# A change to a kernel

A Trainium2 kernel in raw Bass. Each change is traced through the code before it is run; then its result is given, and at the end why.

## The inputs

From the reference program:

~~~python
D_MODEL = 1024
BATCH = 1
SEQ = 256
DEPTH = 4
N_MIXERS = 3
HEAD_DIM = 64
PLE_DIM = 256
D_FF = 4 * D_MODEL
NORM_EPS = 1e-6
NEG_INF = -1e30
Q_BLOCK = 128
REL_BUCKETS = 32
REL_MAX_DIST = 128
REL_HEADS = D_MODEL // HEAD_DIM
DA_HEADS = D_MODEL // (2 * HEAD_DIM)
DA_IN = 3 * D_MODEL
NSA_HEADS = D_MODEL // HEAD_DIM
NSA_KV_GROUPS = 4
NSA_GROUP_SIZE = NSA_HEADS // NSA_KV_GROUPS
NSA_CMP_LEN = 32
NSA_CMP_STRIDE = 16
NSA_CMP_HIDDEN = 256
NSA_SEL_LEN = 64
NSA_TOP_N = 16
NSA_WINDOW = 512
NSA_Q_CHUNK = 64
NSA_FORCE_SCORE = 1e4
NSA_KV_DIM = NSA_KV_GROUPS * HEAD_DIM
NSA_IN = NSA_HEADS * HEAD_DIM + 6 * NSA_KV_DIM + 3 * NSA_HEADS
FOX_HEADS = D_MODEL // HEAD_DIM
FOX_IN = 3 * D_MODEL + FOX_HEADS
N_DA = (DEPTH + 2) // 3
N_NSA = (DEPTH + 1) // 3
N_FOX = DEPTH // 3
DEPTH_2 = 2
D_FF_2 = 2816
SSD_EXPAND = 2
SSD_D_INNER = SSD_EXPAND * D_MODEL
SSD_HEAD_DIM = 64
SSD_HEADS = SSD_D_INNER // SSD_HEAD_DIM
SSD_GROUPS = 4
SSD_HPG = SSD_HEADS // SSD_GROUPS
def setup_inputs(seed=0):
    out = dict(first_inputs(seed))
    for name, value in second_inputs(seed + 1).items():
        if name != "x":
            out[name + "_2"] = value
    return out
def setup_inputs(seed=0):
    import zlib
    import numpy as np
    out = dict(_drawn_inputs(seed))
    spreads = {}
    factors = {'da_subln': 2.905,
     'ln_ffn1_2': 8.0,
     'ln_mix_2': 7.162,
     'conv_b_2': 30.361,
     'd_skip_2': 28.112,
     'ssd_norm_2': 39.371,
     'q_lora_norm_2': 8.0,
     'kv_lora_norm_2': 8.0,
     'q_norm_2': 8.0,
     'k_norm_2': 8.0,
     'ln_ffn2_2': 8.0}
    for name, (base, spread) in spreads.items():
        noise = np.random.default_rng([zlib.crc32(name.encode()), seed]).standard_normal(out[name].shape)
        drawn = base * np.exp(spread * noise) if base else spread * noise
        out[name] = __import__('jax').numpy.asarray(drawn.astype(out[name].dtype))
    for name, factor in factors.items():
        out[name] = (out[name] * factor).astype(out[name].dtype)
    return out
~~~

## The kernel

This version passes the check below. Parts that the changes do not touch are left out, as marked.

~~~python
import math
from contextlib import ExitStack, contextmanager
import numpy as np
import concourse.bass as bass
from concourse import mybir
from concourse.alu_op_type import AluOpType as ALU
F32 = mybir.dt.float32
F32R = mybir.dt.float32r
I32 = mybir.dt.int32
ACT = mybir.ActivationFunctionType
AX = mybir.AxisListType
P = 128
D = 1024
S = 256
NT = S // P
# ... lines 16 to 32 left out
        self.eng, self.n, self.per, self.i, self.last = eng, {}, {}, None, None
        self.m = 0
    def adds(self, s, k=1):
        self.n[s] = self.n.get(s, 0) + k
        self.last = s
        return k
    def skip(self, s, k=1):
        self.n[s] = self.n.get(s, 0) + k
# ... lines 41 to 45 left out
    def next(self, s, k=1):
        self.skip(s, k)
        return self.sofar(s)
# ... lines 49 to 111 left out
def build(nc, d, out, stop=None):
    ctx = ExitStack()
    with ctx:
# ... lines 115 to 122 left out
        ah, al = ahl[:, :, 0, :], ahl[:, :, 1, :]
# ... lines 124 to 133 left out
        ps = ctx.enter_context(nc.psum_tensor("ps", [P, 8, 512], F32))
# ... lines 135 to 139 left out
        s_mm = sem("s_mm")
# ... lines 141 to 159 left out
        s_uh = sem("s_uh")
# ... lines 161 to 170 left out
        s_ol = sem("s_ol")
# ... lines 172 to 179 left out
        s_sg = sem("s_sg")
        s_x = sem("s_x")
# ... lines 182 to 229 left out
        s_dn = sem("s_dn")
# ... lines 231 to 293 left out
        sg = view(ar, 2048, [P, DC, S])
# ... lines 295 to 297 left out
        bank = lambda b: ps[:, b, :].rearrange("p (g t) -> p g t", g=2)
# ... lines 299 to 303 left out
        def load(E, parts, size, least=P * 8):
# ... lines 305 to 309 left out
            for dst, src in parts:
# ... lines 311 to 326 left out
        def act_hi_half(E, part):
            n, half = E.m, S * DC // 2
            E.eng.wait_ge(*((s_raw[n], landed[n]) if part else (s_rawh[n], 16)))
            c = slice(half * part, half * part + half)
# ... lines 331 to 333 left out
        def dve_lo_half(E, part):
            n, half = E.m, S * DC // 2
            E.eng.wait_ge(*((s_hi, n + 1) if part else (s_h0, n + 1)))
            c = slice(half * part, half * part + half)
# ... lines 338 to 340 left out
        def sp_wide(E, w, cols, kc=DC):
# ... lines 342 to 363 left out
        def sp_glu(E, w13, w2, between=None):
# ... lines 365 to 393 left out
        def pe_block(E, cols, kc):
            n = E.m
            E.m += 1
            E.eng.wait_ge(s_lo, n + 1)
            return n, wv(wh, n % NS, cols, kc), wv(wl, n % NS, cols, kc)
        def ends(E, n, last, s):
            last.then_inc(s, E.adds(s))
            read[n] = (s, E.n[s])
        def mm3(o, wa, wb, xa, xb, start, stop):
            nc.tensor.matmul(o, wa, xa, start=start, stop=False)
            nc.tensor.matmul(o, wa, xb, start=False, stop=False)
            return nc.tensor.matmul(o, wb, xa, start=False, stop=stop)
        def pe_T(E, xa, xb, b0, s, cols=S, kc=DC, k0=0, first=True, final=True, width=S, between=None):
            n, a, b = pe_block(E, cols, kc)
            nm = cols // P
            for m in range(nm):
                o = ps[:, b0 + m // 2, (m % 2) * S:(m % 2) * S + width]
                c = slice(m * P, (m + 1) * P)
                for k in range(kc):
                    last = mm3(o, a[:, k, c], b[:, k, c], xa[:, k0 + k], xb[:, k0 + k], first and k == 0 and m % 2 == 0, final and k == kc - 1 and m % 2 == 1)
                if m == nm - 1:
                    ends(E, n, last, s)
# ... lines 416 to 419 left out
        def pe_freeing(E, b0, s):
            n, a, b = pe_block(E, S, DC)
            for k in range(DC):
                for m in range(2):
                    c = slice(m * P, (m + 1) * P)
                    last = mm3(bank(b0)[:, m, :], a[:, k, c], b[:, k, c], ah[:, k], al[:, k], k == 0 and m == 0, k == DC - 1 and m == 1)
                if k < DC - 1:
                    last.then_inc(s_fr, E.adds(s_fr))
            ends(E, n, last, s)
        def pe_wide(E, b0, s, between=None, at=DC - 1):
            n, a, b = pe_block(E, S, DC)
            for m in range(2):
                c, o = slice(m * P, (m + 1) * P), ps[:, b0 + m, :]
# ... lines 433 to 438 left out
                def lows():
                    for k in range(DC):
                        nc.tensor.matmul(o[:, 0:S], b[:, k, c], ah[:, k], start=m == 1 and k == 0, stop=m == 0 and k == DC - 1, skip_group_check=True)
# ... lines 442 to 444 left out
                if m:
                    ends(E, n, both(), s)
# ... lines 447 to 452 left out
        def pe_pair(E, b0, s, after=None, xa=ah, xb=al, first=True, final=True, s2=None, high=True, highs=DC):
            n0, a0, l0 = pe_block(E, S, DC)
            n1, a1, l1 = pe_block(E, S, DC)
            four = [(j, m, n, a, b) for j, n, a, b in ((0, n0, a0, l0), (1, n1, a1, l1)) for m in range(2)]
            for k in range(DC):
                if k or not high:
                    E.eng.wait_ge(s_ol, E.next(s_ol))
                    for j, m, n, a, b in four:
                        c = slice(m * P, (m + 1) * P)
                        last = mm3(bank(b0 + j)[:, m, :], a[:, k, c], b[:, k, c], xa[:, k], xb[:, k],
                                   first and k == 0 and m == 0, final and k == DC - 1 and m == 1)
                        if k == DC - 1 and m:
                            ends(E, n, last, s2 if j and s2 is not None else s)
                else:
                    E.eng.wait_ge(s_oh, E.sofar(s_oh) + 1)
                    for j, m, n, a, b in four:
                        c = slice(m * P, (m + 1) * P)
                        nc.tensor.matmul(bank(b0 + j)[:, m, :], a[:, 0, c], xa[:, 0], start=first and m == 0, stop=False)
                        nc.tensor.matmul(bank(b0 + j)[:, m, :], b[:, 0, c], xa[:, 0], start=False, stop=False)
                    E.eng.wait_ge(s_ol, E.next(s_ol))
# ... lines 473 to 477 left out
        def pe_rows(E, xa, xb, out, s, cols=512, kcs=(4, 4)):
            k0 = 0
            for i, kc in enumerate(kcs):
                n, a, b = pe_block(E, cols, kc)
                final = i == len(kcs) - 1
                for q in range(NT):
                    for k in range(kc):
                        t = slice(q * P, (q + 1) * P)
                        last = mm3(out(q), xa[:, k0 + k, t], xb[:, k0 + k, t], a[:, k, :], b[:, k, :], k0 + k == 0, final and k == kc - 1)
                    if final and q < NT - 1:
                        last.then_inc(s, E.adds(s))
                ends(E, n, last, s if final else s_wd)
                k0 += kc
# ... lines 491 to 495 left out
        def pe_sums(E, pair, pairs, b, at=0):
# ... lines 497 to 526 left out
        def pe_added_sums(E, b, s=s_qv):
# ... lines 528 to 531 left out
        def act_square(E, pair, src, s=s_sq):
# ... lines 533 to 548 left out
        def act_normed(E, nch, b, oh, mid=0, hi=0):
# ... lines 550 to 557 left out
        def dve_normed(E, src, gcol, nch, b, oh, ol, mid=0, lo=0):
# ... lines 559 to 562 left out
            def low(c):
                E.eng.wait_ge(s_oh, E.next(s_oh))
                nc.vector.tensor_tensor(ol[:, c, :], tn[:, c, :], oh[:, c, :].bitcast(F32), ALU.subtract).then_inc(s_ol, E.adds(s_ol))
# ... lines 566 to 573 left out
        def act_scaled(E, gcol, squares=True, his=(), chunks=range(DC), freed=False):
            for c in chunks:
# ... lines 576 to 581 left out
                if gcol is None:
                    nc.scalar.activation(ah[:, c, :], xT[:, c, :], ACT.Copy).then_inc(s_oh, E.adds(s_oh))
                else:
                    nc.scalar.activation(ah[:, c, :], xT[:, c, :], ACT.Copy, scale=gcol(c)).then_inc(s_oh, E.adds(s_oh))
                if squares and c % 2:
                    act_square(E, c // 2, xT[:, c - 1:c + 1, :], s_qd)
        def dve_scaled(E, gcol, c):
            E.eng.wait_ge(s_oh, E.next(s_oh))
            if gcol is None:
                nc.vector.tensor_tensor(al[:, c, :], xT[:, c, :], ah[:, c, :].bitcast(F32), ALU.subtract).then_inc(s_ol, E.adds(s_ol))
            else:
                nc.vector.scalar_tensor_tensor(out=al[:, c, :], in0=xT[:, c, :], scalar=gcol(c), in1=ah[:, c, :].bitcast(F32),
                                               op0=ALU.mult, op1=ALU.subtract).then_inc(s_ol, E.adds(s_ol))
# ... lines 595 to 628 left out
                    E.eng.wait_ge(s_pt0, E.next(s_pt0))
                    nc.vector.tensor_copy(pTl, bank(1)).then_inc(s_ptl, E.adds(s_ptl))
            for q in range(NT):
                E.eng.wait_ge(s_yd, E.next(s_yd))
                nc.vector.reciprocal(r2[:, q:q + 1], std[:, q:q + 1]).then_inc(s_yk, E.adds(s_yk))
                E.eng.wait_ge(s_yk, E.sofar(s_yk))
                for h in range(q, 2):
                    nc.vector.tensor_scalar(orow[:, q, 512 * h:512 * h + 512], ps[:, 4 + 2 * q + h, :], r2[:, q:q + 1], None, ALU.mult).then_inc(s_ywd, E.adds(s_ywd))
            for c in range(DC):
                if c % 2 == 0:
                    E.eng.wait_ge(s_yt, E.next(s_yt))
                nc.vector.scalar_tensor_tensor(out=xT[:, c, :], in0=ps[:, 6 + c % 4 // 2, (c % 2) * S:(c % 2) * S + S], scalar=post(c), in1=xT[:, c, :],
                                               op0=ALU.mult, op1=ALU.add).then_inc(s_x, E.adds(s_x))
                if c:
                    dve_scaled(E, gcol, c - 1)
            dve_scaled(E, gcol, DC - 1)
            if squares:
                dve_last_squares(E)
            dve_lo(E)
        def pe_row_chunks(E, b):
            for c in (2 * b, 2 * b + 1):
                for q in range(NT):
                    o = ps[:, 6 + b % 2, (c % 2) * S + q * P:(c % 2) * S + (q + 1) * P]
                    last = nc.tensor.transpose(o, orow[:, q, c * P:(c + 1) * P], ident[:, :])
            last.then_inc(s_yt, E.adds(s_yt))
        def pe_rows_turned(E):
            E.eng.wait_ge(s_ywa, E.next(s_ywa))
            E.eng.wait_ge(s_ywd, E.next(s_ywd, 3))
            for b in range(2):
                pe_row_chunks(E, b)
# ... lines 659 to 682 stand in the diff
                            w = slice(512 * h, 512 * h + 512)
                            last = mm3(ps[:, 4 + 2 * q + h, :], ah[:, 2 * u + k, t], al[:, 2 * u + k, t], a[:, k, w], b[:, k, w],
                                       u == 0 and k == 0, u == 3 and k == 1)
                        if u == 3 and (q, h) != (1, 1):
                            last.then_inc(s_mm, E.adds(s_mm))
                ends(E, blk, last, s_mm if u == 3 else s_wd)
                if u == 0 and late is not None:
                    late()
                if u == 1:
                    pe_p_rows(E)
        yps = ps[:, 4:8, :].rearrange("p b (g t) -> p (b g) t", g=2)
        N_MLP = F_MLP // S
        N_GLU = F_GLU // S
        def pe_down(E, u, n, s, after=None):
            E.eng.wait_ge(s_hl, E.next(s_hl))
            blk, a, b = pe_block(E, D, 2)
            for m in range(DC):
                for k in range(2):
                    c = slice(m * P, (m + 1) * P)
                    last = mm3(yps[:, m, :], a[:, k, c], b[:, k, c], hh[:, u % 4, k], hl[:, u % 4, k],
                               u == 0 and k == 0 and m % 2 == 0, u == n - 1 and k == 1 and m % 2 == 1)
                if m == DC - 1:
                    ends(E, blk, last, s if u == n - 1 else s_wd)
                elif u == n - 1 and m % 2:
                    last.then_inc(s, E.adds(s))
                if u == n - 1 and after is not None:
                    after(m)
        def pe_down_rows(E, u, n, s, ring=4, glu=False):
            if glu:
                E.eng.wait_ge(s_hh, E.next(s_hh, 2))
            else:
                E.eng.wait_ge(s_hl, E.next(s_hl))
            blk, a, b = pe_block(E, D, 2)
            for q in range(NT):
                t = slice(q * P, (q + 1) * P)
                for h in range(2):
                    o, w = ps[:, 4 + 2 * q + h, :], slice(512 * h, 512 * h + 512)
# ... lines 720 to 726 left out
                    else:
                        for k in range(2):
                            last = mm3(o, hh[:, u % ring, k, t], hl[:, u % ring, k, t], a[:, k, w], b[:, k, w],
# ... lines 730 to 732 left out
            ends(E, blk, last, s if u == n - 1 else s_wd)
# ... lines 734 to 797 left out
        def pe_p_rows(E):
            n, a, b = pe_block(E, S, NT)
# ... lines 800 to 803 left out
            ends(E, n, last, s_pt0)
        def pe_embed(E, s, mid=None):
            n, a, b = pe_block(E, 512, 2)
            for m in range(4):
                if m == 3:
                    pe_rows_turned(E)
                c = slice(m * P, (m + 1) * P)
                for k in range(2):
                    last = mm3(bank(2 + m // 2)[:, m % 2, :], a[:, k, c], b[:, k, c], pT[:, k], pTl[:, k], k == 0, k == 1)
                if m == 1 and mid is not None:
                    last.then_inc(mid, E.adds(mid))
            ends(E, n, last, s)
        def pe_ple(E):
            pe_embed(E, s_md, s_md)
            pe_pair(E, 4, s_mm, lambda k: pe_rows_later(E, k))
            E.skip(s_sg, 4)
            pe_T(E, ah, al, 6, s_mm)
            pe_freeing(E, 7, s_mm)
        def act_ple(E, gcol):
            act_hi(E)
            def gate(j):
                E.eng.wait_ge(s_mm, E.next(s_mm))
                nc.scalar.activation(sg[:, 2 * j:2 * j + 2, :], bank(4 + j), ACT.Tanh, scale=0.5).then_inc(s_sg, E.adds(s_sg))
# ... lines 827 to 837 left out
        def dve_ple(E, gcol, squares):
            E.skip(s_emv)
            dve_lo(E)
            def add(j):
                w = sg[:, 2 * j:2 * j + 2, :]
# ... lines 843 to 846 left out
                E.eng.wait_ge(s_sg, E.next(s_sg))
# ... lines 848 to 883 left out
        def dve_fin(E):
            E.eng.wait_ge(s_xt, 4)
            for q, h, _ in ROWS:
                f = fin[:, q, 512 * h:512 * h + 512]
                E.eng.wait_ge(s_dn, E.next(s_dn))
# ... lines 889 to 895 left out
        def pe_glu(E, s_up, final=False, high=True):
            base, tgs, hs0 = E.n.get(s_hr, 0), E.n.get(s_tg, 0), E.n.get(s_hs, 0)
            def h(u, between=None):
                if u >= 2:
                    E.eng.wait_ge(s_hs, hs0 + 2 * u - 3)
                pe_wide(E, 2, s_md, between)
                if u >= 2:
                    E.eng.wait_ge(s_hs, hs0 + 2 * u - 2)
                else:
                    E.eng.wait_ge(s_tg, tgs + 1)
                    E.eng.wait_ge(s_hr, base + 1)
                pe_wide(E, 0, s_md)
            def spread():
                pe_spread(E, 7, s_rs)
                if final:
                    pe_x_rows(E, 3)
            pe_pair(E, 0, s_md, high=high)
            pe_added_sums(E, 7, s_qr)
            if final:
                for i in range(3):
                    pe_x_rows(E, i)
            h(1, spread)
            E.eng.wait_ge(s_st, E.next(s_st))
            if final:
                E.eng.wait_ge(s_xt, 4)
            for u in range(N_GLU):
                pe_down_rows(E, u, N_GLU, s_up, glu=True)
                if u + 2 < N_GLU:
                    h(u + 2)
            E.skip(s_hr, N_GLU)
            E.skip(s_tg, N_GLU)
            E.skip(s_hs, 2 * N_GLU - 2)
            if final:
                return
            E.eng.wait_ge(s_ywa, E.next(s_ywa, 2))
            for b in range(4):
                if b == 2:
                    E.eng.wait_ge(s_ywd, E.next(s_ywd, 2))
                for c in (2 * b, 2 * b + 1):
                    for q in range(NT):
                        o = ps[:, b, (c % 2) * S + q * P:(c % 2) * S + (q + 1) * P]
                        last = nc.tensor.transpose(o, orow[:, q, c * P:(c + 1) * P], ident[:, :])
                last.then_inc(s_yt, E.adds(s_yt))
        def act_glu(E, final=False):
# ... lines 940 to 961 left out
            for q in range(NT):
                E.eng.wait_ge(s_dn, E.next(s_dn))
                nc.scalar.activation(orow[:, q, 0:512], ps[:, 4 + 2 * q, :], ACT.Copy).then_inc(s_ywa, E.adds(s_ywa))
                E.skip(s_dn)
        def dve_rows(E):
            for q in range(NT):
                E.eng.wait_ge(s_dn, E.next(s_dn, 2))
# ... lines 969 to 1000 left out
        def dve_added(E, scale, gcol=None, los=(0, 0, 0, 1), s=s_x, ready=s_md, b0=4):
# ... lines 1002 to 1024 left out
        def pe_strip(E, kind, b, m, blk, s=s_mm):
            n, wa, wb = blk
            o = ps[:, b, m * S:(m + 1) * S]
            c = slice(m * P, (m + 1) * P)
            for k in range(DC):
                if kind == "v":
                    last = mm3(o, ah[:, k, c], al[:, k, c], wa[:, k, :], wb[:, k, :], m == 0 and k == 0, m == 1 and k == DC - 1)
                else:
                    last = mm3(o, wa[:, k, c], wb[:, k, c], ah[:, k], al[:, k], m == 0 and k == 0, m == 1 and k == DC - 1)
            if m:
                ends(E, n, last, s)
        def act_strip(E, kind, i, b, rooted="k", hi=True):
# ... lines 1037 to 1052 left out
        def pe_scores(E, score, j, scd):
            if j >= 2:
                E.eng.wait_ge(s_scd, scd + j - 1)
            for c in range(2):
                for q, (a, b) in enumerate(COLS):
                    mm = score(j, c, slice(q * P, (q + 1) * P), slice(0, b - a), ps[:, 2 * (j % 2) + c, a:b])
# ... lines 1059 to 1066 left out
        def pe_attention_strips(E, score, value, wide, evicted, scd, rooted="k", tail=None):
# ... lines 1068 to 1098 left out
            def begun(s):
                E.eng.wait_ge(*evicted[order[order.index(s) - 1]])
                blk = pe_block(E, S, DC)
# ... lines 1102 to 1131 left out
        def pe_da_attention(E, score, evicted, scd, turned):
# ... lines 1133 to 1153 left out
            def begun(s):
                E.eng.wait_ge(*evicted[order[order.index(s) - 2]])
                blk = pe_block(E, S, DC)
                pe_strip(E, s[0], STRIP[s], 0, blk)
                return blk
            def ended(s, blk):
                pe_strip(E, s[0], STRIP[s], 1, blk, s_km if s[0] == "k" else s_mm)
            def scores(j):
                E.eng.wait_ge(*evicted["q", j // 2])
                E.eng.wait_ge(*evicted["k", j // 2])
                pe_scores(E, score, j, scd)
            scores(1)
            ended(AHEAD[0][0], begun(AHEAD[0][0]))
            turn(0)
            for j in range(1, 6):
                if j != 3 and j != 1:
                    scores(j + 1)
                blk = begun(AHEAD[j][0])
                if j == 1 or j == 3:
                    scores(j + 1)
                if j == 1:
                    values(0)
                turn(j)
                if j == 5:
                    scores(7)
                ended(AHEAD[j][0], blk)
                if j == 5:
                    E.eng.wait_ge(s_scd, scd + 7)
                    turned((0,))
                values(j)
                if len(AHEAD[j]) > 1:
# ... lines 1185 to 1195 stand in the diff
            pe_out_rows(E, blk1, 1, 1)
            turn(7)
            ends(E, blk0[0], pe_out_rows(E, blk0, 0, 0), s_wd)
            values(7)
            ends(E, blk1[0], pe_out_rows(E, blk1, 1, 0), s_wd)
            pe_p_rows(E)
            turned((2, 3))
            for s in (s_e, s_pm, s_pc, s_od, s_scd):
                E.skip(s, 8)
            for strip in order:
                E.skip(evicted[strip][0])
        def act_da_attention(E, first, gain, middle):
            def probs(j):
                E.eng.wait_ge(s_pt, E.next(s_pt))
                nc.scalar.activation(ptb[j % 2][:, 0, :], ps[:, TURN[j], 0:384], ACT.Copy).then_inc(s_pc, E.adds(s_pc))
            def square(j):
                E.eng.wait_ge(s_od, E.next(s_od))
                if E.seen(s_hn, 1):
                    E.eng.wait_ge(s_hn, E.sofar(s_hn, 1))
                for q in range(NT):
                    act = nc.scalar.activation(osq[:, j % 2, q, :], o4[:, q, j, :], ACT.Square, accum_out=hs[:, 8 * q + j:8 * q + j + 1])
                act.then_inc(s_hn, E.adds(s_hn))
            act_exps(E, 0)
            first()
            for j in range(6):
                probs(j)
                act_exps(E, j + 1)
                for kind, i in AHEAD[j]:
                    act_strip(E, kind, i, STRIP[kind, i], "k", hi=j != 5)
                if 2 <= j < 5:
# ... lines 1226 to 1310 left out
        def act_attention(E, n, strips=None, rooted="k", deep=16, tail=None, first=None, early=(), before={}):
# ... lines 1312 to 1340 left out
        def dve_attention(E, n, kind, table, wide=64, strips=None, deep=16, tail=None, ahead=(), post={}):
# ... lines 1342 to 1401 left out
        def pe_scores_heads(keys_of, fox=False):
            def score(j, c, qs, keys, o):
                lo = slice(64 * c, 64 * c + 64)
# ... lines 1405 to 1414 left out
        def pe_turn_tail(E):
# ... lines 1416 to 1419 left out
            def late():
                pe_turn_bank(E, 3, orow)
            return tail, late
        def act_turn(E, scale=1.0, oh=None, banks=range(4)):
            oh = ah if oh is None else oh
            for b in banks:
# ... lines 1426 to 1429 left out
                last.then_inc(s_uh, E.adds(s_uh))
        def dve_turn(E, scale=1.0, oh=None, ol=None, banks=range(4)):
            oh, ol = (ah, al) if oh is None else (oh, ol)
            for b in banks:
                E.eng.wait_ge(s_uh, E.next(s_uh))
# ... lines 1435 to 1438 left out
                last.then_inc(s_ol, E.adds(s_ol, 2))
# ... lines 1440 to 1531 left out
        def pe_chunks(E, b0, s):
            a, b = wv(wh, E.m, S, DC), wv(wl, E.m, S, DC)
            cols = [slice(m * P, (m + 1) * P) for m in range(2)]
            for k in range(DC):
                E.eng.wait_ge(s_ol, E.next(s_ol))
# ... lines 1537 to 1540 left out
                for m, c in enumerate(cols):
                    nc.tensor.matmul(bank(b0)[:, m, :], a[:, k, c], ah[:, k], start=m == 0 and k == 0, stop=False)
                    nc.tensor.matmul(bank(b0)[:, m, :], a[:, k, c], al[:, k], start=False, stop=False)
# ... lines 1544 to 1547 left out
                for m, c in enumerate(cols):
                    last = nc.tensor.matmul(bank(b0)[:, m, :], b[:, k, c], ah[:, k], start=False, stop=m == 1 and k == DC - 1)
            n = E.m
            E.m += 1
            ends(E, n, last, s)
        def pe_halves(E, b0, s):
            a, b = wv(wh, E.m, S, DC), wv(wl, E.m, S, DC)
            for k in range(DC):
# ... lines 1556 to 1559 left out
                for m in range(2):
                    c = slice(m * P, (m + 1) * P)
                    last = mm3(bank(b0)[:, m, :], a[:, k, c], b[:, k, c], ah[:, k], al[:, k], m == 0 and k == 0, m == 1 and k == DC - 1)
            n = E.m
            E.m += 1
            ends(E, n, last, s)
        def act_start(E, gcol):
# ... lines 1567 to 1574 left out
            def chunks(*cs):
                for c in cs:
                    E.eng.wait_ge(s_x0, (1, 1, 2, 3)[c // 2])
                    nc.scalar.activation(ah[:, c, :], xT[:, c, :], ACT.Copy, scale=gcol(c)).then_inc(s_oh, E.adds(s_oh))
# ... lines 1579 to 1632 left out
        def sp_qkv(E, w, between=None, narrow=None):
# ... lines 1634 to 1644 left out
        def pe_first(E, b, s=s_mm):
            blk = pe_block(E, S, DC)
# ... lines 1647 to 1651 left out
        def pe_value_strip(E, b):
            pe_added_sums(E, 3)
            blk = pe_block(E, S, DC)
# ... lines 1655 to 1657 left out
        def pe_da(E, layer):
# ... lines 1659 to 1678 left out
            else:
                blk = pe_block(E, S, DC)
# ... lines 1681 to 1742 left out
        def pe_narrow(E, cols, kc, xa, xb, b, s):
# ... lines 1744 to 1746 left out
            for k in range(kc):
                c = slice(k * cols, k * cols + P)
                last = mm3(ps[:, b, 0:S], wh[:, n % NS, c], wl[:, n % NS, c], xa[:, k], xb[:, k], k == 0, k == kc - 1)
            ends(E, n, last, s)
        def pe_fox(E):
# ... lines 1752 to 1755 left out
            pe_narrow(E, 16, 8, ah, al, 2, s_km)
# ... lines 1757 to 1767 left out
        def pe_fox_attention(E, score, evicted, scd):
# ... lines 1769 to 1777 left out
            def values(j):
# ... lines 1779 to 1786 left out
                for c in range(2):
                    h = slice(64 * c, 64 * c + 64)
                    nc.tensor.matmul(o[h, :], v4[:, 0, j, h], ptb[j % 2][:, c, 0:S], start=True, stop=False, skip_group_check=True)
                for c in range(2):
                    h = slice(64 * c, 64 * c + 64)
                    mm = nc.tensor.matmul(o[h, P:S], v4[:, 1, j, h], ptb[j % 2][:, c, S:], start=False, stop=True, skip_group_check=True)
                mm.then_inc(s_fo, E.adds(s_fo))
            def strip(s, m, blk=None):
                if m == 0:
                    E.eng.wait_ge(*evicted[order[order.index(s) - 1]])
                    blk = pe_block(E, S, DC)
# ... lines 1798 to 1818 left out
            E.eng.wait_ge(s_ol, E.next(s_ol, 2))
            E.eng.wait_ge(s_fe, 6)
            E.eng.wait_ge(*evicted["v", 3])
            blk0 = pe_block(E, D, 2)
            pe_out_rows(E, blk0, 0, 1)
            values(6)
            E.eng.wait_ge(s_ol, E.next(s_ol, 2))
            blk1 = pe_block(E, D, 2)
            pe_out_rows(E, blk1, 1, 1)
            turn(7)
            ends(E, blk0[0], pe_out_rows(E, blk0, 0, 0), s_wd)
            values(7)
            ends(E, blk1[0], pe_out_rows(E, blk1, 1, 0), s_wd)
# ... lines 1832 to 1843 left out
        def act_fox(E):
# ... lines 1845 to 1854 left out
            def out(j):
# ... lines 1856 to 1859 left out
                else:
                    nc.scalar.activation(ah[:, j, :], o, ACT.Copy).then_inc(s_uh, E.adds(s_uh))
            def rounded(b):
                E.eng.wait_ge(s_fe, 2 * b + 2)
                nc.scalar.activation(ah[:, 2 * b:2 * b + 2, :], yT[:, 2 * b:2 * b + 2, :], ACT.Copy).then_inc(s_uh, E.adds(s_uh))
# ... lines 1865 to 1883 left out
        def dve_fox(E):
# ... lines 1885 to 1894 left out
            h = slice(0, H64)
# ... lines 1896 to 1930 left out
            def low(c, n):
                E.eng.wait_ge(s_uh, E.next(s_uh))
                x = yT[:, c:c + 2, :] if n == 2 else bank(FOUT[c])[:, 0:1, :]
                nc.vector.tensor_tensor(al[:, c:c + n, :], x, ah[:, c:c + n, :].bitcast(F32), ALU.subtract).then_inc(s_ol, E.adds(s_ol, n))
# ... lines 1935 to 2000 left out
        def pe_nsa(E):
# ... lines 2002 to 2008 left out
            def hidden(n, b0):
                for h in range(2):
                    blk, a, b = pe_block(E, S, DC)
                    for k in range(DC):
                        last = mm3(ps[0:60, b0, 0:S], gah[n][:, 8 * h + k], gal[n][:, 8 * h + k], a[:, k, :], b[:, k, :], h == 0 and k == 0, h == 1 and k == DC - 1)
                    ends(E, blk, last, s_mm if h else s_wd)
# ... lines 2015 to 2063 left out
            blk = pe_block(E, S, DC)
# ... lines 2065 to 2067 left out
            pe_T(E, ah, al, 5, s_km)
            pe_rows(E, ah, al, lambda q: ps[:, 2, 64 * q:64 * q + 48], s_mm, cols=48, kcs=(8,))
# ... lines 2070 to 2080 left out
            for j in range(16):
# ... lines 2082 to 2087 left out
                if j in (0, 2, 4, 5):
# ... lines 2089 to 2092 left out
                    blk = pe_block(E, S, DC)
# ... lines 2094 to 2103 left out
                elif j == 6:
                    evicted("kwin")
                    blk = pe_block(E, S, DC)
# ... lines 2107 to 2144 left out
            def late():
                for b in range(2, 4):
                    pe_turn_bank(E, b, orow)
            return late
        def act_keys(E, v, b):
            for gp in range(2):
                src = ps[64 * gp:64 * gp + 64, b, :].rearrange("p (g t) -> p g t", g=2)
                for half in (slice(0, 64), slice(64, P)):
# ... lines 2153 to 2164 left out
        def act_nsa(E):
# ... lines 2166 to 2179 left out
            for n in range(2):
                E.eng.wait_ge(s_gb, n + 1)
                nc.scalar.activation(gah[n], gat[n], ACT.Copy).then_inc(s_uh, E.adds(s_uh))
# ... lines 2183 to 2257 left out
        def dve_nsa(E):
# ... lines 2259 to 2279 left out
            for v in range(2):
                E.eng.wait_ge(s_uh, E.next(s_uh))
# ... lines 2282 to 2298 left out
            def added(i):
# ... lines 2300 to 2304 left out
            def between(j):
# ... lines 2306 to 2315 left out
                elif j == 3:
                    E.eng.wait_ge(s_cw, 1)
                    step(nc.vector.memset, kcT, 0.0)
                    for c in range(2):
                        half = slice(64 * c, 64 * c + 64)
# ... lines 2321 to 2326 left out
                if j == 8:
                    E.eng.wait_ge(s_cs, NT)
                    E.eng.wait_ge(s_pz, 2)
                    for a in range(4):
                        q, h, n = a // 2, slice(8 * (a % 2), 8 * (a % 2) + 8), (7, NCMP)[a // 2]
# ... lines 2332 to 2341 left out
                elif j in (13, 15):
                    added({13: 1, 15: 2}[j])
            dve_attention(E, 16, "nsa", True, strips=between, deep=8, ahead=range(1, 11), post={13: lambda: added(0)})
            dve_turn(E, banks=(0, 1))
            added(3)
# ... lines 2347 to 2384 left out
        cqh, cql = view(ar_r, 2048, [P, 4, S]), view(ar_r, 3072, [P, 4, S])
# ... lines 2386 to 2446 left out
        def act_turnq(E, layer, u):
# ... lines 2448 to 2450 left out
            for i, b in enumerate(TB[u % 2]):
# ... lines 2452 to 2454 left out
                last.then_inc(s_uh, E.adds(s_uh))
        def dve_turnq(E, layer, u):
            norm = gg("ssd_norm_2", layer, 16)
            for i, b in enumerate(TB[u % 2]):
                E.eng.wait_ge(s_uh, E.next(s_uh))
# ... lines 2460 to 2462 left out
                last.then_inc(s_ol, E.adds(s_ol, 2))
        def pe_ssd(E, layer):
# ... lines 2465 to 2483 left out
            def z_half(i):
                n, a, b = pe_block(E, 512, 4)
                for q in range(NT):
                    for k in range(4):
                        t = slice(q * P, (q + 1) * P)
                        last = mm3(ps[:, q, :], ah[:, 4 * i + k, t], al[:, 4 * i + k, t], a[:, k, :], b[:, k, :], i == 0 and k == 0, i == 1 and k == 3)
                    if i == 1 and q == 0:
                        last.then_inc(s_mm, E.adds(s_mm))
                ends(E, n, last, s_mm if i else s_wd)
            def products(g):
                for q in range(NT):
                    t = slice(q * P, (q + 1) * P)
# ... lines 2496 to 2513 left out
            pe_narrow(E, 32, 8, ah, al, 7, s_mm)
            for i in range(2, 12):
                if i >= 4:
                    E.eng.wait_ge(s_cin, cin0 + i - 3)
                pe_T(E, ah, al, i % 4, s_mm)
# ... lines 2519 to 2524 left out
            for g in range(4):
# ... lines 2526 to 2548 left out
                if g < 3:
                    pe_T(E, ah, al, 4, s_mm)
                else:
                    pe_narrow(E, 64, 8, ah, al, 4, s_mm)
# ... lines 2553 to 2573 left out
            pe_T(E, ah, al, 4, s_mm)
            E.skip(s_ev)
            E.eng.wait_ge(s_ya, eight + 7)
            for u in range(4):
                for b in range(2):
# ... lines 2579 to 2581 left out
                    n, wa, wb = pe_block(E, 512, 4)
                    for k in range(4):
                        if b == 0:
                            E.eng.wait_ge(s_ol, E.next(s_ol))
                        for m in (2, 3, 0, 1) if u == b == k == 0 else range(4):
                            c = slice(m * P, (m + 1) * P)
                            if u == b == k == m == 0:
                                E.eng.wait_ge(s_ev, E.sofar(s_ev))
                            last = mm3(yps[:, 4 * b + m, :], wa[:, k, c], wb[:, k, c], bhq[u % 2][:, k], blq[u % 2][:, k],
# ... lines 2591 to 2593 left out
                    ends(E, n, last, s_md if u == 3 else s_wd)
# ... lines 2595 to 2616 left out
        def act_ssd(E, layer):
# ... lines 2618 to 2628 left out
            for i in range(13):
# ... lines 2630 to 2651 left out
                if i >= 1:
                    E.eng.wait_ge(s_u, E.next(s_u))
                    nc.scalar.activation(cex[:, (i - 1) % 2], cout[:, (i - 1) % 4], ACT.Tanh).then_inc(s_uh, E.adds(s_uh))
# ... lines 2655 to 2741 left out
            act_latent(E, 4, 2, cqh)
# ... lines 2743 to 2746 left out
        def dve_latent(E, src, gcol, r, nch, at, oh, ol):
            def low(c):
                E.eng.wait_ge(s_oh, E.next(s_oh))
                nc.vector.tensor_tensor(ol[:, c, :], tn[:, at + c, :], oh[:, c, :].bitcast(F32), ALU.subtract).then_inc(s_ol, E.adds(s_ol))
# ... lines 2751 to 2757 left out
        def dve_ssd(E, layer):
            four, eight, dt = 4 * layer, 8 * layer, 9 * layer
            r = slice(0, 32)
# ... lines 2761 to 2766 left out
            for i in range(13):
# ... lines 2768 to 2786 left out
                if i >= 1:
                    j = SEQ[i - 1]
                    E.eng.wait_ge(s_uh, E.next(s_uh))
# ... lines 2790 to 2890 left out
            dve_latent(E, cqT, gg("q_lora_norm_2", layer, 4), rk[:, 1, :], 4, 2, cqh, cql)
# ... lines 2892 to 2920 left out
        def score_rope(j, c, q, a, b):
            lo = slice(64 * c, 64 * c + 64)
            return nc.tensor.matmul(ps[:, 2 * (j % 2) + c, a:b], qkr[lo, j, 0, q * P:(q + 1) * P], qkr[lo, j, 1, 0:b - a], start=False, stop=q == NT - 1)
        def pe_mla(E, layer):
            kc, qc, eight = 5 * layer, 6 * layer, 8 * layer
            ev, sg = E.sofar(s_ev), E.sofar(s_sg)
            E.skip(s_oh, 6)
            E.eng.wait_ge(s_ol, E.next(s_ol, 2))
            for b in range(2):
                n, wa, wb = pe_block(E, 1024, 2)
                for q in range(NT):
                    t = slice(q * P, (q + 1) * P)
                    for h in range(2):
                        i = 2 * q + h
                        if b:
                            E.eng.wait_ge(s_ev, ev + i + 1)
                        elif i == 2:
                            E.eng.wait_ge(s_st, E.next(s_st))
                        for k in range(2):
                            last = mm3(ps[:, i, :], ckh[:, k, t], ckl[:, k, t], wa[:, k, 512 * h:512 * h + 512], wb[:, k, 512 * h:512 * h + 512], k == 0, k == 1)
                        if i < 3:
                            last.then_inc(s_mm, E.adds(s_mm))
                ends(E, n, last, s_mm)
            for b in range(1, 4):
                E.eng.wait_ge(s_ev, ev + 4 + b + 1)
                pe_T(E, ah, al, b, s_mm)
            E.eng.wait_ge(s_ev, ev + 5)
            E.skip(s_ev, 8)
            E.skip(s_sg, 4)
            E.skip(s_gd, 4)
            E.eng.wait_ge(s_ol, E.next(s_ol, 4))
            E.eng.wait_ge(s_kc, kc + 5)
            E.eng.wait_ge(s_sg, sg + 2)
            ev += 8
            for b in range(2):
                for j in (2 * b, 2 * b + 1):
                    for q in range(NT):
# ... lines 2958 to 2965 stand in the diff
                    for q in range(NT):
                        last = nc.tensor.transpose(ps[:, 4 + b, (h % 2) * S + q * P:(h % 2) * S + (q + 1) * P], rows[:, q, h, :], ident[:, :])
                last.then_inc(s_tp, E.adds(s_tp))
            E.eng.wait_ge(s_ev, ev + 2)
            pe_T(E, cqh, cql, 0, s_mm, cols=512, kc=4)
            E.eng.wait_ge(s_ev, ev + 4)
            pe_T(E, cqh, cql, 4, s_mm, cols=512, kc=4)
            E.eng.wait_ge(s_ev, ev + 6)
            E.eng.wait_ge(s_qc, qc + 3)
            for b, at in ((0, 3), (1, 6)):
                for j in (2 * b, 2 * b + 1):
                    for q in range(NT):
                        last = nc.tensor.transpose(ps[:, at, (j % 2) * S + q * P:(j % 2) * S + (q + 1) * P],
                                                   rb[:, q, 2 * j:2 * j + 2, :].rearrange("p h n -> p (h n)"), ident[:, :])
                last.then_inc(s_tp, E.adds(s_tp))
            def query_sums(m):
                if m == 0:
                    E.eng.wait_ge(s_sq, E.next(s_sq, 4))
                    for q in range(NT):
                        for h in range(8):
                            last = nc.tensor.matmul(ps[:, 2, 8 * q + h:8 * q + h + 1], sqn[:, h, q * P:(q + 1) * P], ones[:, 0:1], start=q == 0 and h == 0, stop=q == 1 and h == 7)
                    last.then_inc(s_qc, 1)
            E.skip(s_ev, 12)
            scd, e, pc, od, sg = (E.n.get(s, 0) for s in (s_scd, s_e, s_pc, s_od, s_sg))
            def scores(j):
                if j >= 2:
                    E.eng.wait_ge(s_scd, scd + j - 1)
                for product in (score_nope, score_rope):
                    for q, (a, b) in enumerate(COLS):
                        for c in range(2):
# ... lines 2996 to 3013 left out
            def gate(j, between=None):
                if j:
                    E.eng.wait_ge(s_sg, sg + j)
                pe_T(E, ah, al, 7, s_mm, between=between)
# ... lines 3018 to 3044 left out
            for s in (s_scd, s_e, s_pc, s_od, s_sg):
                E.skip(s, 4)
            pe_pair(E, 4, s_md, last_bank, high=False, highs=0)
            pe_T(E, ah, al, 6, s_md)
            E.eng.wait_ge(s_sg, E.sofar(s_sg))
            pe_T(E, ah, al, 7, s_md)
            E.skip(s_gd, 4)
            pe_pair(E, 4, s_md, xa=bh, xb=bl, high=False)
            pe_T(E, bh, bl, 6, s_md)
            pe_T(E, bh, bl, 7, s_md)
        def act_mla(E, layer, gcol):
# ... lines 3056 to 3071 left out
            for b in range(4):
# ... lines 3073 to 3076 left out
                nc.scalar.activation(ge1[:, b % 2], bank(b) if b else gsum0[:, :, :], ACT.Tanh, scale=0.5).then_inc(s_sg, E.adds(s_sg))
# ... lines 3078 to 3101 left out
            def gate(b, turns=(), hi=True):
# ... lines 3103 to 3105 left out
                nc.scalar.activation(ge2[b][:, :, :], bank(7), ACT.Tanh, scale=0.5).then_inc(s_sg, E.adds(s_sg))
# ... lines 3107 to 3118 left out
            def turned(b):
                E.eng.wait_ge(s_tp, E.next(s_tp))
                for c in (2 * b, 2 * b + 1):
                    last = nc.scalar.activation(ah[:, c, :], bank(b)[:, c % 2, :], ACT.Copy)
                last.then_inc(s_uh, E.adds(s_uh))
# ... lines 3124 to 3203 left out
        def dve_gate1(E, b):
            g = ge1[:, b % 2]
            E.eng.wait_ge(s_sg, E.next(s_sg))
# ... lines 3207 to 3210 left out
        def dve_mla(E, layer, gcol):
# ... lines 3212 to 3262 left out
            def turned(b):
                E.eng.wait_ge(s_uh, E.next(s_uh))
                for c in (2 * b, 2 * b + 1):
                    nc.vector.tensor_tensor(al[:, c, :], bank(b)[:, c % 2, :], ah[:, c, :].bitcast(F32), ALU.subtract).then_inc(s_ol, E.adds(s_ol))
# ... lines 3267 to 3280 left out
            turned(2)
            turned(3)
            for _ in range(3):
                dve_lo(E)
            def low(c):
                E.eng.wait_ge(s_oh, E.next(s_oh))
                nc.vector.tensor_tensor(bl[:, c, :], mg[:, c, :], bh[:, c, :].bitcast(F32), ALU.subtract).then_inc(s_ol, E.adds(s_ol))
            for b in range(4):
                g, m = ge2[b][:, :, :], mg[:, 2 * b:2 * b + 2, :]
                E.eng.wait_ge(s_md, E.next(s_md))
                E.eng.wait_ge(s_sg, E.next(s_sg))
                nc.vector.scalar_tensor_tensor(out=g, in0=g, scalar=1.0, in1=bank(4 + b), op0=ALU.add, op1=ALU.mult).then_inc(s_gd, E.adds(s_gd))
                E.eng.wait_ge(s_gd, E.sofar(s_gd))
                nc.vector.tensor_tensor(m, m, g, ALU.add).then_inc(s_mg, E.adds(s_mg, 2))
                if b:
                    low(2 * b - 2)
                    low(2 * b - 1)
                if b == 2:
                    dve_lo(E)
            low(DC - 2)
            low(DC - 1)
            dve_lo(E)
            dve_added(E, 0.5, gcol, (0, 2, 1, 1))
        def pe_mix(E):
            for pair in range(4):
                pe_sums(E, pair, 4, 0)
            pe_spread(E, 3, s_rb)
        def act_mix(E):
            for b in range(4):
                E.eng.wait_ge(s_x, E.next(s_x, 2))
# ... lines 3311 to 3317 stand in the diff
            pe_glu(E, s_dn, layer + 1 == DEPTH2)
        def act_second(E, layer):
            act_glu(E)
            act_mix(E)
            act_ssd(E, layer)
            act_mla(E, layer, gg("ln_ffn2_2", layer, 8))
            act_glu(E, layer + 1 == DEPTH2)
            if layer + 1 < DEPTH2:
                act_scaled(E, gg("ln_ffn1_2", layer + 1, 8))
                act_hi(E)
        def dve_second(E, layer):
            dve_glu(E)
            dve_rows(E)
            dve_added(E, 0.5, None, (0, 0, 0, 0), s_x, s_yt, 0)
            dve_normed(E, xT, gg("ln_mix_2", layer, 8), DC, 3, ah, al, lo=1)
            dve_ssd(E, layer)
            dve_mla(E, layer, gg("ln_ffn2_2", layer, 8))
            dve_glu(E)
            if layer + 1 < DEPTH2:
                dve_rows(E)
                dve_added(E, 0.5, gg("ln_ffn1_2", layer + 1, 8), (0, 0, 0, 1), s_x, s_yt, 0)
            else:
                dve_fin(E)
        block = ctx.enter_context(nc.Block())
        @block.sync
        def _(eng):
            E = Track(eng)
            sp_first(E)
            for layer in range(DEPTH):
                if layer % 3 == 0:
                    sp_qkv(E, d["da_w_in"][layer // 3], sp_consts if layer == 0 else None)
                    sp_outs(E, d["da_w_out"][layer // 3], layer)
                elif layer == 1:
                    sp_nsa(E)
                else:
                    sp_fox(E)
                sp_rest(E, layer)
            for layer in range(DEPTH2):
                sp_second(E, layer)
            sp_fin(E)
        @block.gpsimd
        def _(eng):
            E = Track(eng)
            pool_start(E)
            for layer in range(DEPTH):
                pool_added(E, 3)
                if layer == 1:
                    pool_nsa(E)
                pool_added(E, 3)
            for _ in range(2 * DEPTH2):
                pool_added(E, 4)
        @block.tensor
        def _(eng):
            E = Track(eng)
            pe_start(E)
# ... lines 3373 to 3384 stand in the diff
                pe_second(E, layer)
            if E.m != len(sizes):
                raise ValueError(f"{E.m} blocks used, {len(sizes)} loaded")
        @block.scalar
        def _(eng):
            E = Track(eng)
            act_first(E)
            act_start(E, g1(0, 0))
            for layer in range(DEPTH):
                if layer % 3 == 0:
                    act_da(E, layer)
                    act_subln(E, 1)
                    act_turn(E, lambda c: subl[:, layer // 3:layer // 3 + 1], banks=(2, 3))
                elif layer == 1:
                    act_nsa(E)
                else:
                    act_fox(E)
                act_rows_post(E, g1(layer, 2), True, 4)
                act_mlp(E)
                act_rows_post(E, None, False, 0)
                act_ple(E, g1(layer + 1, 0) if layer + 1 < DEPTH else gg("ln_ffn1_2", 0, 8))
            for layer in range(DEPTH2):
                act_second(E, layer)
            if E.m != len(sizes):
                raise ValueError(f"{E.m} blocks rounded, {len(sizes)} loaded")
        @block.vector
        def _(eng):
            E = Track(eng)
            dve_start(E, g1(0, 0))
            for layer in range(DEPTH):
                if layer % 3 == 0:
# ... lines 3416 to 3444 left out
            if E.m != len(sizes):
                raise ValueError(f"{E.m} blocks split, {len(sizes)} loaded")
# ... lines 3447 to 3465 left out
~~~

## The check

Each version is built for the chip and then run in the instruction-level simulator with its race detector on. The run must end, and the outputs must be finite and agree with the reference within bounds. A version can fail by a data race, a semaphore race, a deadlock, NaN or inf, wrong values, a read of memory that it has not written, or a refusal by the build. The simulator fills memory that was never written with NaN and refuses most reads of bytes that still belong to an earlier tile.

## Change 1, to the kernel above

~~~diff
--- before.py
+++ after.py
@@ -659,24 +659,35 @@
         def pe_rows_later(E, k):
             if k in (1, 3):
                 pe_row_chunks(E, 2 + k // 2)
-        def pe_out_rows(E, blk, u, q):
+        def pe_out_rows(E, blk, u, q, split=False):
             n, a, b = blk
             t = slice(q * P, (q + 1) * P)
-            for h in range(2):
-                for k in range(2):
-                    w = slice(512 * h, 512 * h + 512)
-                    last = mm3(ps[:, 4 + 2 * q + h, :], ah[:, 2 * u + k, t], al[:, 2 * u + k, t], a[:, k, w], b[:, k, w],
-                               u == 0 and k == 0, u == 3 and k == 1)
+            parts = [(ps[:, 4 + 2 * q + h, :], 2 * u + k, k, slice(512 * h, 512 * h + 512)) for h in range(2) for k in range(2)]
+            if split:
+                E.eng.wait_ge(s_uh, E.next(s_uh))
+                for o, c, k, w in parts:
+                    nc.tensor.matmul(o, ah[:, c, t], a[:, k, w], start=u == 0 and k == 0, stop=False)
+                    nc.tensor.matmul(o, ah[:, c, t], b[:, k, w], start=False, stop=False)
+                E.eng.wait_ge(s_ol, E.next(s_ol, 2))
+                for o, c, k, w in parts:
+                    last = nc.tensor.matmul(o, al[:, c, t], a[:, k, w], start=False, stop=u == 3 and k == 1)
+                return last
+            for o, c, k, w in parts:
+                last = mm3(o, ah[:, c, t], al[:, c, t], a[:, k, w], b[:, k, w], u == 0 and k == 0, u == 3 and k == 1)
             return last
-        def pe_outs(E, late, added=None, us=range(4)):
+        def pe_outs(E, late, added=None, us=range(4), split=()):
             for u in us:
-                E.eng.wait_ge(s_ol, E.next(s_ol, 2))
+                if u not in split:
+                    E.eng.wait_ge(s_ol, E.next(s_ol, 2))
                 blk, a, b = pe_block(E, D, 2)
                 for q in range(NT):
                     if u == 0 and q == 1:
                         E.eng.wait_ge(s_od, E.sofar(s_od))
                         if added is not None:
                             E.eng.wait_ge(s_ca, added)
+                    if u in split and q == 0:
+                        last = pe_out_rows(E, (blk, a, b), u, q, True)
+                        continue
                     t = slice(q * P, (q + 1) * P)
                     for h in range(2):
                         for k in range(2):
@@ -1185,11 +1196,11 @@
                     ended(AHEAD[j][1], begun(AHEAD[j][1]))
             turned((1,))
             turn(6)
-            E.eng.wait_ge(s_ol, E.next(s_ol, 2))
             E.eng.wait_ge(s_od, od + 6)
             E.eng.wait_ge(*evicted["v", 3])
             blk0 = pe_block(E, D, 2)
-            pe_out_rows(E, blk0, 0, 1)
+            pe_out_rows(E, blk0, 0, 1, True)
+            E.skip(s_uh)
             values(6)
             E.eng.wait_ge(s_ol, E.next(s_ol, 2))
             blk1 = pe_block(E, D, 2)
@@ -2958,8 +2969,15 @@
                         last = nc.tensor.transpose(ps[:, b, (j % 2) * S + q * P:(j % 2) * S + (q + 1) * P],
                                                    rb[:, q, 2 * j:2 * j + 2, :].rearrange("p h n -> p (h n)"), ident[:, :])
                 last.then_inc(s_tp, E.adds(s_tp))
-            E.eng.wait_ge(s_sg, sg + 4)
-            pe_rows(E, cqh, cql, lambda q: ps[:, 2 + q, :], s_mm, kcs=(4,))
+            n, wa, wb = pe_block(E, 512, 4)
+            for q in range(NT):
+                t = slice(q * P, (q + 1) * P)
+                E.eng.wait_ge(s_sg, sg + 3 + q)
+                for k in range(4):
+                    last = mm3(ps[:, 2 + q, :], cqh[:, k, t], cql[:, k, t], wa[:, k, :], wb[:, k, :], k == 0, k == 3)
+                if q == 0:
+                    last.then_inc(s_mm, E.adds(s_mm))
+            ends(E, n, last, s_mm)
             for b in range(4):
                 E.eng.wait_ge(s_gd, eight + b + 1)
                 for h in (2 * b, 2 * b + 1):
@@ -3311,7 +3329,7 @@
                 act_square(E, b, xT[:, 2 * b:2 * b + 2, :], s_sq)
             act_normed(E, DC, 0, ah, hi=1)
         def pe_second(E, layer):
-            pe_glu(E, s_dn, high=layer == 0)
+            pe_glu(E, s_dn)
             pe_mix(E)
             pe_ssd(E, layer)
             pe_mla(E, layer)
@@ -3373,12 +3391,15 @@
             for layer in range(DEPTH):
                 if layer % 3 == 0:
                     pe_da(E, layer)
-                    pe_outs(E, None, us=(2, 3))
+                    pe_outs(E, None, us=(2, 3), split=(2,))
+                    E.skip(s_uh)
                 elif layer == 1:
                     pe_outs(E, pe_nsa(E), 4)
+                    E.skip(s_uh, 6)
                 else:
                     pe_fox(E)
                     pe_outs(E, None, us=(2, 3))
+                    E.skip(s_uh, 5)
                 pe_mlp(E)
                 pe_ple(E)
             for layer in range(DEPTH2):
~~~

### Trace

1. The hunks in order.
 - `pe_out_rows` and `pe_outs` gain a split form. It waits `s_uh`, runs the products with `ah`, waits `s_ol`, then runs the products with `al`, into banks 4+2q+h.
 - `pe_da_attention`: the `s_ol` wait in front of blk0 moves inside `pe_out_rows(E, blk0, 0, 1, True)`, banks 6 and 7, followed by one `s_uh` skip.
 - `pe_mla`: `pe_rows` into banks 2 and 3 is written out, with `s_sg` waits `sg + 3` and `sg + 4`.
 - `pe_second`: `high=layer == 0` goes, so the first `pe_glu` of layer 1 takes `high=True`. This concerns banks 0 and 1, `s_oh` and `s_ol`.
 - The tensor block: `split=(2,)` and `s_uh` skips of 1, 6 and 5.

2. `s_uh` numbers. `act_turn` ends each bank with `last.then_inc(s_uh, E.adds(s_uh))`, so a DA layer adds 4. The PE takes 1 (u=0), skips to 2, takes 3 (u=2), skips to 4. The NSA layer adds 2 for `gah` plus 4 banks, which is the skip of 6. Fox has `rounded(b)` on pairs and `out(j)` singly. Three pairs and chunks 6 and 7 give 5, matching the `s_fe` wait of 6 and the skip. Layer 3 therefore starts at 15 and waits 16 and 18. Some increment sites of `act_nsa` and `act_fox` are left out, but the visible sums agree. All visible increments come from ACT, so no wait is met by a mixture of engines.

3. Does `s_uh` cover the bytes read? Value 1 follows bank 0 of `act_turn`, which writes `ah` chunks 0 and 1. The split call with u=0 reads `ah[:, 0:2]`. Value 3 follows bank 2, chunks 4 and 5, read by u=2. `al` is read only after `E.next(s_ol, 2)`. In `pe_outs`, u=2, q=0 consumes that `s_ol` step, then q=1 runs the ordinary products with both halves present. u=3 waits its own 2. The `continue` skips only increments guarded by `u == 3`, and q=1 sets `last` before `ends`. These counts stay aligned.

4. Accumulation flags of the split. For u=0, parts are (h0,k0), (h0,k1), (h1,k0), (h1,k1). Start is true at k=0 in each bank, and each h is its own bank, so one start falls in each of banks 6 and 7. The `al` products add with start false. For u=2 no start occurs, so the sums from u=0 and u=1 remain. The stop at u=3 is untouched.

5. Are banks 6 and 7 free at the earlier start? `E.eng.wait_ge(s_od, od + 6)` and `wait_ge(*evicted["v", 3])` still stand in front, together with the `s_uh` wait inside. The TURN table and the bank of `values` are left out, so the remaining ordering formerly given by `s_ol` cannot be read completely. No visible access contradicts it.

6. `pe_mla`. ACT's gates go `bank(b) if b else gsum0`, one `s_sg` each. `sg + 3` follows the tanh of bank 2 and `sg + 4` that of bank 3. q=0 writes bank 2 and q=1 writes bank 3. At q=0 ACT may be reading bank 3, a different bank, which the Trainium skill's page on PSUM allows. `cqh` and `cql` are covered by the earlier `E.next(s_ol, 4)`. One `s_mm` after q=0 and one through `ends` match what `pe_rows` issued with `kcs=(4,)`. The block is still [512, 4]. Waiting `s_lo` before `s_sg` adds no cycle, since both were waited before the first product earlier too.

7. `pe_glu` with high now true for layer 1. Is the `s_oh` number right? The second GLU of layer 0 already used the default, and nothing lies between it and this one on the PE except another identical pair's bookkeeping. The hidden lines 473 to 477 hold the rest. The threshold means chunk 0 of the new `ah`, so no count fault is visible.

8. What does that wait order? The low path was: k=0, `E.eng.wait_ge(s_ol, E.next(s_ol))`, then products into `bank(b0 + j)` for j=0,1. The new path is `E.eng.wait_ge(s_oh, E.sofar(s_oh) + 1)`, then
 `nc.tensor.matmul(bank(b0 + j)[:, m, :], a[:, 0, c], xa[:, 0], start=first and m == 0, stop=False)`.
 With b0=0 it writes bank 0 and, at j=1, bank 1 before any `s_ol` wait.

9. Who last used banks 0 and 1? The non-final GLU of layer 0 ends with transposes of `orow` into `ps[:, b, ...]`, b = 0 to 3, each followed by `s_yt`. DVE then runs `dve_added(E, 0.5, gg("ln_ffn1_2", layer + 1, 8), (0, 0, 0, 1), s_x, s_yt, 0)`, whose last argument is b0=0. Banks 0 to 3 thus hold the residual additions for chunks 0-1, 2-3, 4-5 and 6-7. Bank 1 carries chunks 2 and 3.

10. First trip by hand. DVE adds bank 0 into xT chunks 0 and 1 and raises `s_x`. ACT in `act_scaled` copies chunk 0 into `ah` and raises `s_oh`. That releases the PE, which writes bank 0, then bank 1. DVE's read of bank 1 comes after its bank 0 work. Does anything tie that read to the first `s_oh`? ACT's chunk 0 depends on xT chunk 0 only, through a wait in lines 576 to 581, not printed. The PE's preceding waits are `s_ywa`, `s_ywd` and the weight block's `s_lo`. The first two concern the filling of `orow`, not the reading of the transposed banks. Nothing printed closes it.

11. Why did the old wait protect it? The body of `dve_added` is left out, but the visible `dve_mla` loop has the form add bank b, then `if b: low(2 * b - 2)`, and the chunk loop of `post` adds c before `dve_scaled(E, gcol, c - 1)`. With additions by bank, al chunk 0 follows the read of bank 1, so the first `s_ol` ordered it; the first `s_oh` comes before. Correction to a possible doubt about layer 0: its first GLU writes banks 0 and 1 while the PLE adds were out of other banks (`pe_ple` targets 2 to 7), and the second GLU follows `dve_added` with b0=4. Only layer 1's first GLU has the adds in banks 0 to 3, which is exactly the case the removed argument excluded.

12. Weighing. The split, the `s_uh` totals and the `s_sg` waits hold as far as printed. The `high` change lets TensorE write bank 1 while VectorE may still have its read of chunks 2 and 3 ahead. That is an unordered write after read, and a bank collision if they overlap. The race detector should report it; wrong residual values would only follow from it. The forecast is a data race in PSUM bank 1 at the start of layer 1's first GLU.

Verdict before the run: it fails with a data race (chance of passing: 8 in 100).

### Result

The version failed with a data race.

~~~text
PsumBankConflict: PSUM bank conflict (core 0): PE WRITE(ps) and the earlier DVE READ(ps) both use PSUM bank 1, partitions 0-31, and nothing orders them: the earlier instruction is DVE instruction #1906 and engine PE is only synchronized with DVE instructions through #1905.
Prior Instruction I-28313 : DVE TensorScalarPtr out=[dt.float32@xT_set+512:[[2048, 128], [1, 512]]] in=[dt.float32@ps_set+512:[[4096, 128], [1, 512]], 0.5, dt.float32@xT_set+512:[[2048, 128], [1, 512]]] op0=AluOpType.mult reverse0=False op1=AluOpType.add reverse1=False apply_transpose=False is_tensor_scalar_addr=False is_scalar_tensor_tensor=True is_tensor_tensor_scan=False negate_second_output=False  update:S[s_x]+=2
Current Instruction I-15881 :  PE Matmult out=[dt.float32@ps_set+512:[[4096, 128], [1, 256]]] in=[dt.float32r@ahl_set:[[4096, 128], [1, 256]], dt.float32r@wh_set+2048:[[8192, 128], [1, 128]]] start_tensor_calc=True stop_tensor_calc=False tile_size=(128, 128) tile_position=(0, 0) 
~~~

## Trying a fix

Steps 9 to 12 found this: DVE instruction #1906 reads bank 1 (`ps_set+512`) and raises `s_x`, while the PE, ordered only through #1905, writes that bank with `start`. A repair must hold only the `j == 1` products of layer 1 until `s_ol`, the order the passing version had.

~~~diff
--- before.py
+++ after.py
@@ -451,5 +451,5 @@
             nc.vector.tensor_tensor(dst, ps[:, b0:b0 + 2, 0:S], dst, ALU.add).then_inc(s_hs, E.adds(s_hs))
             E.eng.wait_ge(s_hs, E.sofar(s_hs))
-        def pe_pair(E, b0, s, after=None, xa=ah, xb=al, first=True, final=True, s2=None, high=True, highs=DC):
+        def pe_pair(E, b0, s, after=None, xa=ah, xb=al, first=True, final=True, s2=None, high=True, highs=DC, held=False):
             n0, a0, l0 = pe_block(E, S, DC)
             n1, a1, l1 = pe_block(E, S, DC)
@@ -468,4 +468,6 @@
                     for j, m, n, a, b in four:
                         c = slice(m * P, (m + 1) * P)
+                        if held and j and m == 0:
+                            E.eng.wait_ge(s_ol, E.sofar(s_ol) + 1)
                         nc.tensor.matmul(bank(b0 + j)[:, m, :], a[:, 0, c], xa[:, 0], start=first and m == 0, stop=False)
                         nc.tensor.matmul(bank(b0 + j)[:, m, :], b[:, 0, c], xa[:, 0], start=False, stop=False)
@@ -905,5 +907,5 @@
                 E.eng.dma_start(rows[q, :, 512 * h:512 * h + 512], fin[:, q, 512 * h:512 * h + 512]).then_inc(s_out, 16)
             E.eng.wait_ge(s_out, 16 * 4)
-        def pe_glu(E, s_up, final=False, high=True):
+        def pe_glu(E, s_up, final=False, high=True, held=False):
             base, tgs, hs0 = E.n.get(s_hr, 0), E.n.get(s_tg, 0), E.n.get(s_hs, 0)
             def h(u, between=None):
@@ -921,5 +923,5 @@
                 if final:
                     pe_x_rows(E, 3)
-            pe_pair(E, 0, s_md, high=high)
+            pe_pair(E, 0, s_md, high=high, held=held)
             pe_added_sums(E, 7, s_qr)
             if final:
@@ -3330,5 +3332,5 @@
             act_normed(E, DC, 0, ah, hi=1)
         def pe_second(E, layer):
-            pe_glu(E, s_dn)
+            pe_glu(E, s_dn, held=layer > 0)
             pe_mix(E)
             pe_ssd(E, layer)
~~~

Bank 0 is still written early, after the first `s_oh`, which follows its read. Bank 1 now waits for the same `s_ol` count that released it before the change. `E.sofar(s_ol) + 1` advances no counter, so the later `E.next(s_ol)` keeps its number. The DVE's first low half does not need these products, so no deadlock is expected. The remaining risk is a fault hidden later in layer 1. Chance of passing: 90 in 100.

The patched version passed the check.

The run confirms that the two waits together leave no reported fault in the simulator; the patched version was not run on a chip. The patch cures the fault by ordering. It gives up, in layer 1's first GLU, the early start of the `j == 1` products and keeps that of bank 0. That bank 0's read precedes the first `s_oh`, and that the first low half needs none of these products, rested on left-out lines, though the pass agrees. The instruction numbers in the text before the patch come from the message, not from steps 9 to 12. Holding only the `j == 1` products is not the only repair: the old `high=layer == 0` ordered both banks.

## Why change 1 failed

The deciding rule is that two engines using one PSUM bank in the same 32-partition quadrant must be ordered. The message reports such a pair with nothing to order it, and the Trainium skill's PSUM page adds that a TensorE write meeting a VectorE read in one bank and quadrant raises `PSUM_COLLISION` and can return wrong data. Before the change, layer 1's wait on `s_ol` stood in front of both banks. An early write would also destroy unread sums. A chip could therefore be harmed (not run).

The trace in hindsight. The forecast was right, by the true cause. Steps 8 to 10 decided it: `s_oh` releases writes to banks 0 and 1 while the bank 1 add is still open.

Step 7 is false in "nothing lies between it and this one on the PE except another identical pair's bookkeeping". Between the two `pe_pair` calls lies the rest of layer 0's second GLU, including its transposes into banks 0 to 3, as step 9 says.

Several steps rested on left-out lines: 2 on unseen `s_uh` sites, 3 on where DA banks 0 and 1 are turned, 5 on TURN and the bank of `values`, 10 on ACT's wait, and 11 on the body of `dve_added`. The patched version keeps the split and the `s_uh` counts, so its pass shows no fault from what 2, 3 and 5 left open, for the simulator only; a wait later than needed would pass too. It also agrees with step 11's reading that the first `s_ol` follows the bank 1 read.

To carry over. When a PE wait on a late semaphore is exchanged for an earlier one, check every PSUM bank the released matmuls write, not just the operand they read. For each bank, find the last read or write by another engine in the same quadrant and see whether the earlier semaphore, or another wait that stays, still follows it.
